# A change to a kernel

A Trainium2 kernel in raw Bass. Each change is traced through the code before it is run; then its result is given, and at the end why.

## The inputs

From the reference program:

~~~python
D_MODEL = 2048
BATCH = 1
SEQ = 128
DEPTH = 2
DEC_BATCH = 1
DEC_SEQ = 128
PAST_LEN = 128
GRID_W = 64
ROPE_THETA = 10000.0
Q_BLOCK = 128
EPS = 1e-6
HEAD_DIM = 128
N_EVEN = (DEPTH + 1) // 2
N_ODD = DEPTH // 2
DA_HEADS = 8
DA_SUB = HEAD_DIM // 2
GQ_HEADS = 8
GQ_KV_HEADS = 2
GQ_REP = GQ_HEADS // GQ_KV_HEADS
ML_HEADS = 8
ML_DK = 128
ML_DV = 128
ML_CHUNK = 64
ML_CONV = 3
MLA_HEADS = 8
MLA_Q_RANK = 512
MLA_KV_RANK = 256
MLA_NOPE = 128
MLA_ROPE = 64
MLA_V = 128
D_FF = 5632
FFN_CONV = 3
EVEN_WIDTHS = (DA_HEADS * HEAD_DIM, DA_HEADS * HEAD_DIM, DA_HEADS * HEAD_DIM,
               GQ_HEADS * HEAD_DIM, GQ_KV_HEADS * HEAD_DIM, GQ_KV_HEADS * HEAD_DIM)
ODD_WIDTHS = (ML_HEADS * ML_DK, ML_HEADS * ML_DK, ML_HEADS * ML_DV, ML_HEADS * ML_DV,
              4 * ML_HEADS, MLA_Q_RANK, MLA_KV_RANK, MLA_ROPE)
EVEN_IN = sum(EVEN_WIDTHS)
ODD_IN = sum(ODD_WIDTHS)
EVEN_MIX = DA_HEADS * HEAD_DIM + GQ_HEADS * HEAD_DIM
~~~

The reference program's inputs, by name, type and shape:

~~~text
x_prompt: float32 [1, 128, 2048]
x_sample: float32 [1, 128, 2048]
cache_da_k: float32 [1, 1, 8, 2, 128, 64]
cache_da_v: float32 [1, 1, 8, 128, 128]
cache_gq_k: float32 [1, 1, 2, 128, 128]
cache_gq_v: float32 [1, 1, 2, 128, 128]
cache_mla_ckv: float32 [1, 1, 128, 256]
cache_mla_kpe: float32 [1, 1, 128, 64]
state_ml_C: float32 [1, 1, 2, 8, 128, 128]
state_ml_n: float32 [1, 1, 2, 8, 128]
state_ml_m: float32 [1, 1, 2, 8]
c: float32 [1, 2048]
c_ctx: float32 [2048]
norm1_g: float32 [2, 2048]
norm2_g: float32 [2, 2048]
w_mod: float32 [2, 2048, 12288]
b_mod: float32 [2, 12288]
even_w_in: float32 [1, 2048, 4608]
even_w_out: float32 [1, 2048, 2048]
da_lambda: float32 [1, 4, 64]
da_subln_g: float32 [1, 128]
gq_q_norm_g: float32 [1, 128]
gq_k_norm_g: float32 [1, 128]
odd_w_in: float32 [1, 2048, 4960]
odd_w_out: float32 [1, 2048, 2048]
ml_conv_w: float32 [1, 3, 2048]
ml_conv_b: float32 [1, 2048]
ml_gate_b: float32 [1, 32]
ml_norm_g: float32 [1, 128]
mla_q_norm_g: float32 [1, 512]
mla_w_uq: float32 [1, 512, 1536]
mla_kv_norm_g: float32 [1, 256]
mla_w_ukv: float32 [1, 256, 2048]
ffn_w_up: float32 [2, 2048, 11264]
ffn_conv_w: float32 [2, 3, 11264]
ffn_conv_b: float32 [2, 11264]
ffn_w_down: float32 [2, 5632, 2048]
final_norm_g: float32 [2048]
~~~

## The kernel

This version passes the check below. Parts that the changes do not touch are left out, as marked.

~~~python
from contextlib import ExitStack
import concourse.bass as bass
import numpy as np
from concourse import mybir
F32 = mybir.dt.float32
F32R = mybir.dt.float32r
ALU = mybir.AluOpType
ACT = mybir.ActivationFunctionType
X_AXIS = mybir.AxisListType.X
P = 128
D = 2048
KD = D // P
T = 128
NT = 2 * T
DEPTH = 2
# ... lines 16 to 19 left out
SUB = 64
# ... lines 21 to 26 left out
LAM_INIT = 0.8 - 0.6
MASKED = -1.0e30
RAW = 8
SPLIT = 4
CHUNKS = 2
SLABW = 512
GROUP = SLABW // P
MOD_SLABS = KD // CHUNKS
BATCH = 4
LEAD_COLUMNS = 48
PAIR = 2
MOD_GROUPS = 6 * D // SLABW
MOD_BANK, SPREAD_BANK, SUM_BANK = 4, 6, 7
# ... lines 40 to 45 left out
NCONST = 1441
QUAD = 32
# ... lines 48 to 84 left out
PCOL = {}
_at = 0
for _name, _rows in PARAMS:
    PCOL[_name] = _at
    _at += _rows
NPAR = _at
# ... lines 91 to 128 left out
        self.sem, self.base = sem, 0
    def at(self, n):
        return self.base + n
    def advance(self, n):
        self.base += n
def wait(eng, sem, value):
    if not isinstance(value, int) or value > 0:
        eng.wait_ge(sem, value)
# ... lines 137 to 142 left out
        own = [("own", g, k) for g in range(groups) for k in range(per_group)]
        mod = [("mod", g, k) for g in range(mods) for k in range(MOD_SLABS)]
        self.paired = bool(own and mod)
        self.seq = [] if self.paired else own + mod
# ... lines 147 to 157 left out
        self.next = None
    def own(self, i, o):
        return self.own0 + i * len(self.own_at) + o
# ... lines 161 to 181 left out
    own = group = mod = half = 0
    held = [0] * RAW
    for n, ph in enumerate(phases):
        ph.own0, ph.group0, ph.mod0, ph.half0 = own, group, mod, half
# ... lines 186 to 193 left out
        ph.next = phases[n + 1] if n + 1 < len(phases) else None
# ... lines 195 to 198 left out
    for at, (f, i, s) in enumerate(line):
        held = holds[s % RAW]
# ... lines 201 to 217 left out
    first = [(f, i, s, after) for freed, at, f, i, s, after in due if freed < 0]
    for freed, at, f, i, s, after in due:
# ... lines 220 to 237 left out
def trunk(nc, ins, outs):
    ctx = ExitStack()
    with ctx:
        def sb(name, shape, dt=F32, scope=ctx):
            return scope.enter_context(nc.sbuf_tensor(name, shape, dt))
        def tally(name):
            return Tally(ctx.enter_context(nc.semaphore(name)))
# ... lines 245 to 248 left out
        const = sb("const", [P, NCONST])
        par = sb("par", [P, NPAR])
        mod = sb("mod", [P, DEPTH, 6 * KD, 2])
        norm_gain = sb("norm_gain", [P, DEPTH, 2, KD, 2])
        cond = sb("cond", [P, KD, QUAD + 2])
        mod_rows = sb("mod_rows", [P, SLABW])
        mod_sums = sb("mod_sums", [P, GROUP, 2 * PAIR])
        lam = sb("lam", [P, 1])
        sums = sb("sums", [P, NT])
        rt = sb("rt", [P, 2])
        spare = sb("spare", [P, 1])
        lead = sb("lead", [P, LEAD_COLUMNS])
# ... lines 261 to 266 stand in the diff
        hi_done = tally("hi_done")
        lo_done = tally("lo_done")
        slab_used = tally("slab_used")
# ... lines 270 to 272 left out
        summed = tally("summed")
# ... lines 274 to 289 left out
        mod_done = tally("mod_done")
# ... lines 291 to 295 left out
        small_in = tally("small_in")
        tokens_in = tally("tokens_in")
        lam_in = tally("lam_in")
        state_in = tally("state_in")
        pool_step = tally("pool_step")
        stored = tally("stored")
        pe_step = tally("pe_step")
        act_step = tally("act_step")
        dve_step = tally("dve_step")
        def one(n):
            return n if isinstance(n, int) else bass.ds(n, 1)
# ... lines 307 to 363 left out
        def sp_first(sp):
            for f, i, s, after in first_loads:
                load_slab(sp, f, i, s, after)
        def sp_stream(sp, f):
            def body(i, first, last):
                n = 0 if first else f.iters - 1 if last else 1
                for g, m, s, after in f.loads.get(n, []):
                    if g is f and not first and not last:
                        load_slab(sp, f, i + (m - n), s, held_before(f, i + (m - n), s))
                    else:
                        load_slab(sp, g, m, s, after)
            rolled(sp, f.iters, body)
# ... lines 376 to 389 left out
        def split_stream(eng, f, split, places, also=None, left=(), beside=None, held=None):
            owns = len(f.own_at)
            def body(i, first, last):
                for s, (kind, g, k) in enumerate(f.seq):
                    run_pieces(f, places, i, s, first, left)
                    if kind == "mod":
                        continue
                    if beside and first:
                        beside(eng, f.own_at.index(s))
                    ahead = f.own_at.index(s) + SPLIT
                    if ahead < owns:
                        due = f, i, ahead
                    elif not last:
                        due = f, i + 1, ahead - owns
                    else:
                        due = f.next, 0, ahead - owns
                    if held is not None and last and s == f.slabs - 1:
                        held.append(lambda due=due: split(eng, *due))
                    elif due[0] is not None:
                        split(eng, *due)
                        if also:
                            also(eng, *due)
            rolled(eng, f.iters, body)
            return left_over(f, places)
        def placed(f, pieces, mod_pieces, beside=()):
            return [(end + d, piece, g)
                    for ends, all_ in ((f.ends, pieces), (f.mod_ends, mod_pieces))
                    for g, end in enumerate(ends) for d, piece in enumerate(all_) if piece is not None
                    ] + [(f.slabs - MOD_SLABS, piece, 0) for piece in beside if f.mods and not f.groups]
        def run_pieces(f, places, i, s, first, left=()):
# ... lines 420 to 431 left out
        def product_stream(pe, f, slab_products, left, beside=None, mod_steps=()):
            places = placed(f, [], [None, None, lambda i, p: turn_mod(pe, f, i, p)],
                            [lambda i, p, one=one: one(pe) for one in mod_steps])
            def body(i, first, last):
                for s, (kind, g, k) in enumerate(f.seq):
# ... lines 437 to 439 left out
                    else:
                        o = f.own_at.index(s)
                        pe.wait_ge(lo_done.sem, f.own(i, o) + 1)
                        if k == 0:
                            out = 2 * (f.group(i, g) - 1)
                            wait(pe, summed.sem, out - 1 if f.by_halves else out)
                        if f.by_halves:
                            products = slab_products(i, o, g, k, out if k == 0 else 0)
                        else:
                            products = slab_products(i, o, g, k)
                        products.then_inc(slab_used.sem, 1)
                    run_pieces(f, places, i, s, first, left)
                    if beside and first and kind == "own":
                        beside(pe, o)
            rolled(pe, f.iters, body)
# ... lines 455 to 460 stand in the diff
            for c in range(CHUNKS):
                n = CHUNKS * k + c
                quad = QUAD * (n % QUADS)
                mm = pe.matmul(banks[quad:quad + QUAD, f.mod_bank(p), :], cond[:, n, columns], raw[:, s % RAW, c, :],
                               start=n < QUADS and not second, stop=n >= KD - QUADS and bool(second))
            return mm
        def copy_mod_rows(act, f, i, p):
            n = f.pair(i, p)
            act.wait_ge(mod_used.sem, f.mod_slab(i, MOD_SLABS * (PAIR * p + PAIR - 1) + MOD_SLABS - 1) + 1)
            wait(act, rows_turned.sem, n)
            act.activation(mod_rows[:], banks[:, f.mod_bank(p), :], ACT.Copy).then_inc(rows_out.sem, 1)
        def turn_mod(pe, f, i, p):
            n = f.pair(i, p)
            if f.mod0 == 0 and p == 0:
                pe.wait_ge(tokens_in.sem, 32)
            pe.wait_ge(rows_out.sem, n + 1)
            for t in range(GROUP):
                mm = pe.transpose(banks[:, f.mod_bank(p), P * t:P * t + P], mod_rows[:, P * t:P * t + P], ident)
# ... lines 479 to 484 stand in the diff
            columns = mod.rearrange("p l t c -> p (l t) c")
            quads = banks[:, f.mod_bank(p), :].rearrange("p (t q s) -> p t s q", t=GROUP, q=QUADS)
            wait(dve, mod_done.sem, n)
            dve.tensor_reduce(mod_sums[:], quads[:, :, 0:2 * PAIR], X_AXIS, ALU.add).then_inc(mod_summed.sem, 1)
            dve.wait_ge(mod_summed.sem, n + 1)
            tiles = tiles_at(tile, GROUP * PAIR)
            dve.tensor_tensor(columns[:, tiles, :].rearrange("p (v t) c -> p v t c", v=PAIR),
                              mod_sums[:].rearrange("p t (v c) -> p v t c", v=PAIR),
                              over(bias[:, tiles].rearrange("p (v t) -> p v t", v=PAIR), 2), ALU.add
                              ).then_inc(mod_done.sem, 1)
# ... lines 495 to 503 left out
        def tile_products(pe, slot, first_bank, moving, start, stop, out, more):
# ... lines 505 to 516 left out
            for c in range(CHUNKS):
                if c and more:
                    more(pe)
                for t in range(GROUP):
                    if c == 0 and t == GROUP // 2:
                        wait(pe, summed.sem, out)
                    mm = tile_chunk(t, c)
            return mm
        def split_products(pe, f, operand, ready, left, beside=None, mod_steps=()):
            def one(i, o, g, k, out):
                more = ready(i, o)
                return tile_products(pe, o % SPLIT, f.first_bank(g), operand(o, k), k == 0, k == f.per_group - 1, out, more)
            return product_stream(pe, f, one, left, beside, mod_steps)
        with ExitStack() as scope:
            lam_rows = sb("lam_rows", [P, 4 * SUB], scope=scope)
# ... lines 532 to 571 stand in the diff
        A, V, E = act_step, dve_step, pe_step
        PARTS, LEAD = KD // CHUNKS, 3
        def inverse_norm():
# ... lines 575 to 588 left out
            def on_dve(dve):
                dve.wait_ge(norm_summed.sem, norm_summed.at(1))
                dve.tensor_scalar(rt[:].unsqueeze(2), banks[:, SUM_BANK, 0:4].rearrange("p (s n) -> p s n", s=2)[:, :, 0:1],
                                  1.0 / D, EPS, ALU.mult, ALU.add).then_inc(norm_mean.sem, 1)
# ... lines 593 to 596 left out
        def norm_over():
            for t in (norm_summed, norm_mean, norm_root, norm_inv, norm_spread):
                t.advance(1)
# ... lines 600 to 605 stand in the diff
            sum_pe, sum_act, sum_dve = inverse_norm()
            spans = [(c, c + 1) for c in range(CHUNKS)] + [(CHUNKS * b, CHUNKS * b + CHUNKS) for b in range(1, PARTS)]
# ... lines 608 to 624 left out
            def low(dve, b):
                dve.wait_ge(xs_hi.sem, xs_hi.at(b + 1))
                dve.tensor_tensor(xs[:, tiles(b), NT:2 * NT], h[:, tiles(b)], xs[:, tiles(b), 0:NT].bitcast(F32),
                                  ALU.subtract).then_inc(xs_lo.sem, 1)
            def on_act(act):
                if not spread:
                    sum_act(act)
                for b in range(lead):
                    modulate(act, b)
                    if between and b >= CHUNKS - 1:
                        between[0](act, b - CHUNKS + 1)
# ... lines 636 to 642 stand in the diff
                for b in range(lead):
                    multiply(dve, b)
# ... lines 645 to 651 left out
            def act_at(act, o):
                if o + lead < parts:
                    modulate(act, o + lead)
            def dve_at(dve, o):
# ... lines 656 to 659 left out
            def ready(pe, k):
                pe.wait_ge(xs_lo.sem, xs_lo.at(k + CHUNKS if k else 1))
# ... lines 662 to 668 left out
        def project(phases, operands, act_pieces, dve_pieces, moving=(None, None, None, None), products=None,
                    before=None, beside=None, start=0, mod_beside=()):
            before = before or {}
            beside = beside or {}
            def steps(n, name):
                given = [b[name] for b in (before if n == start else {}, beside.get(n, {})) if name in b]
                if not given:
                    return None
                def all_steps(eng, o):
                    for one in given:
                        one(eng, o)
                return all_steps
            def ahead(name, eng):
                if name in before:
                    before[name](eng)
            def ready(pe, f, i, o):
                kind, g, k = f.seq[f.own_at[o]]
                more = None
                if "ready" in before and f is phases[start] and isinstance(i, int) and i == 0 and g == 0:
                    before["ready"](pe, k)
                    if k == 0:
                        more = before.get("rest")
                for n, b in beside.items():
                    if f is phases[n] and "ready" in b:
                        b["ready"](pe, g, k)
                if f is moving[0]:
                    moving[3](pe, f, i, o)
                return more
            def also(split_moving):
                def split_if_due(eng, f, i, s):
                    if f is moving[0]:
                        split_moving(eng, f, i, s)
                return split_if_due if moving[0] is not None else None
            def bound(eng, f, pieces):
# ... lines 703 to 779 stand in the diff
                before["over"]()
        def group_used(f, i, g):
            return f.own(i, f.per_group * (g + 1) - 1) + 1
# ... lines 783 to 797 left out
        def square_half(act, sq, q, n, first=0, back=0):
# ... lines 799 to 803 left out
        def fold_half(dve, sq, q, n, back=0):
            dve.wait_ge(squared.sem, squared.at(2 * q + n + 1 - back))
            a, b = sq[:, 2 * n], sq[:, 2 * n + 1]
            if q == 0 and n == 0:
                dve.tensor_tensor(sums[:], a, b, ALU.add).then_inc(folded.sem, 1)
                return
            dve.tensor_tensor(a, a, b, ALU.add).then_inc(paired.sem, 1)
# ... lines 811 to 820 stand in the diff
                two = tb[:, 2 * n:2 * n + 2].rearrange("p t (s n) -> p t s n", s=2)
                made = banks[:, f.first_bank(g) + n, :].rearrange("p (t s n) -> p t s n", t=2, s=2)
                dve.tensor_tensor(two, made, over(gate[:, tiles, :], T), ALU.mult).then_inc(summed.sem, 1)
                dve.wait_ge(summed.sem, 2 * f.group(i, g) + n + 1)
                dve.tensor_tensor(x[:, tiles], x[:, tiles], tb[:, 2 * n:2 * n + 2], ALU.add).then_inc(resid.sem, 1)
            def add(dve, f, i, g):
# ... lines 827 to 837 left out
        def convolution(u, y, weight, bias, count, y_free):
            def take(act, f, i, g):
                wait(act, tap[2].sem, tap[2].at(count(f, i, g)))
# ... lines 841 to 863 left out
        def ffn(l):
            ups, down = [ph["up", l]], ph["down", l]
            with ExitStack() as scope:
# ... lines 867 to 880 left out
                def silu(act, f, i, g):
                    if g == 0:
                        act.wait_ge(tap[2].sem, tap[2].at(f.group(i, g) - ups[0].group0 + 1))
                        act.activation(y[:, 0], y[:, 0], ACT.Silu).then_inc(silu_done.sem, 1)
# ... lines 885 to 890 left out
                act_pieces, dve_pieces = convolution(u, y, weight, column(bias_col),
# ... lines 892 to 896 left out
                def moving_hi(act, f, i, s):
                    if s < f.per_group and isinstance(i, int) and i == 0:
                        act.wait_ge(act_done.sem, act_done.at(chunk0(s) // GROUP + 1))
                    act.activation(xs[:, slot_of(s), 0:NT], acts[:, chunk0(s):chunk0(s) + CHUNKS], ACT.Copy
                                   ).then_inc(mov_hi.sem, 1)
                def moving_lo(dve, f, i, s):
                    dve.wait_ge(mov_hi.sem, mov_hi.at(i * f.slabs + s + 1))
# ... lines 904 to 910 stand in the diff
                        [[*dve_pieces, multiply]] * len(ups) + [dve_resid],
                        moving=(down, moving_hi, moving_lo,
                                lambda pe, f, i, s: pe.wait_ge(mov_lo.sem, mov_lo.at(i * f.slabs + s + 1))),
                        before=norm_before(l, 1, xs, acts[:, 0:KD]))
# ... lines 915 to 933 left out
        kv_out = tally("kv_out")
# ... lines 935 to 944 left out
        misc_done = tally("misc_done")
# ... lines 946 to 954 left out
        def even_layer(l):
            QA, KA, VA, QB, KB, VB = 0, 8, 16, 24, 32, 34
            VA_P, VB_P, VA_S, VB_S = 0, 8, 10, 18
# ... lines 958 to 960 left out
            with ExitStack() as scope:
# ... lines 962 to 964 left out
                turned = sb("turned0", [P, 20, P], scope=scope)
# ... lines 966 to 1005 left out
                GQ = 2 * 3
# ... lines 1007 to 1309 left out
                def on_pool(pool):
# ... lines 1311 to 1333 left out
                    pool.dma_start(outs["new_da_v"], turned[:, VA_P:VA_P + 8]).then_inc(kv_out.sem, 16)
                    pool.dma_start(outs["new_gq_v"], turned[:, VB_P:VB_P + 2]).then_inc(kv_out.sem, 16)
                    pool.wait_ge(kv_out.sem, kv_out.at(48))
                sum_pe, sum_act, sum_dve = inverse_norm()
# ... lines 1338 to 1341 left out
                def first_folds(dve):
                    for q in range(KD // GROUP):
                        for n in range(2):
                            fold_half(dve, first_sq, q, n, back=8)
# ... lines 1346 to 1353 stand in the diff
                         lambda s, k: xs[:, CHUNKS * k:CHUNKS * k + CHUNKS]],
                        [[], [copy_out(qkv, EVEN_ORDER)], b_act, a_act], [[], [], b_dve, a_dve],
                        before=dict(norm, pool=on_pool, act_first=first_squares, dve_first=first_folds), start=1,
                        beside={1: beside_at(0),
                                2: dict(beside_at(IN_SLABS), ready=lambda pe, g, k: mix_split(pe, g, 4 + k)),
# ... lines 1359 to 1373 left out
        def mlstm(kq, prj, sc, turned, m_end, mix):
            R = 2 * HEADS
            with ExitStack() as scope:
                ee = sb("ee", [P, 4 * HEADS, T], scope=scope)
                va = sb("va", [P, R, P + 1], scope=scope)
                c0 = sb("c0", [P, R, P + 1], scope=scope)
                k_tok = sb("k_tok", [P, HEADS, P], scope=scope)
# ... lines 1381 to 1386 stand in the diff
                        sp.dma_start(c0[:], ins["state"]).then_inc(small_in.sem, 16)
                        sp.dma_start(outs["new_ml_m"], m_end[0:HEADS], allow_slow_non_contiguous=True
                                     ).then_inc(stored.sem, 16)
                        sp.wait_ge(stored.sem, stored.at(16))
                    @block.gpsimd
                    def _(pool):
                        pool.memset(va[:, :, P:P + 1], 1.0)
                    @block.scalar
                    def _(act):
                        for b in range(6):
                            act.wait_ge(E.sem, E.at(1 + b))
                            dst = va[:, 4 * b:4 * b + 4, 0:P] if b < 4 else k_tok[:, 4 * b - R:4 * b - R + 4]
                            act.activation(dst, banks[:, 1 + b, :].rearrange("p (n t) -> p n t", t=P), ACT.Copy)
                    @block.tensor
                    def _(pe):
                        tiles = [prj[:, VM + h, T * s:T * s + T] for s in range(2) for h in range(HEADS)]
                        tiles += [kq[:, HEADS + h, 0:T] for h in range(HEADS)]
                        for n, tile in enumerate(tiles):
                            tr = pe.transpose(banks[:, 1 + n // 4, P * (n % 4):P * (n % 4) + P], tile, ident)
                            if n % 4 == 3:
                                tr.then_inc(E.sem, 1)
# ... lines 1408 to 1413 left out
                    def _(sp):
                        sp.wait_ge(small_in.sem, small_in.at(16))
# ... lines 1416 to 1439 left out
                    def _(act):
                        for j in range(8):
                            act.wait_ge(V.sem, V.at(1 + j))
                            act.activation(ee[:, 4 * j:4 * j + 4], ee[:, 4 * j:4 * j + 4], ACT.Exp).then_inc(A.sem, 1)
# ... lines 1444 to 1471 left out
                    def _(pe):
                        for n in range(4):
                            d, s = divmod(n, 2)
                            wait(pe, V.sem, V.at(3 * (n - 2) + 3) if n >= 2 else 0)
                            for h in range(HEADS):
                                out = pair_banks(n)[:, h, 0:P + 1]
                                mm = pe.matmul(out, ee[:, R * d + HEADS * s + h], va[:, HEADS * s + h],
                                               start=True, stop=s == 0)
                                if s == 1:
                                    mm = pe.matmul(out, qa[:, HEADS * d + h], c0[:, HEADS * d + h],
                                                   start=False, stop=True)
                            mm.then_inc(E.sem, 1)
                    @block.scalar
                    def _(act):
                        act.activation(prj[:, OM:OM + HEADS], prj[:, OM:OM + HEADS], ACT.Sigmoid)
                        for n in range(4):
                            act.wait_ge(E.sem, E.at(n + 1))
                            if n >= 2:
                                act.wait_ge(V.sem, V.at(3 * (n - 2) + 3))
                            act.activation(den[:, n % 2].unsqueeze(2), pair_banks(n)[:, :, P:P + 1], ACT.Abs
                                           ).then_inc(A.sem, 1)
# ... lines 1493 to 1518 left out
                    def _(sp):
                        for d in range(2):
                            sp.wait_ge(V.sem, V.at(7 + d))
                            sp.dma_start(outs["new_state"][:, HEADS * d:HEADS * d + HEADS],
                                         new_c[:, HEADS * d:HEADS * d + HEADS]).then_inc(stored.sem, 16)
                        sp.wait_ge(stored.sem, stored.at(32))
# ... lines 1525 to 1550 left out
                    def _(act):
                        act.activation(qa[:], hbuf, ACT.Square).then_inc(A.sem, 1)
                        act.wait_ge(V.sem, V.at(4))
                        r = den[:].rearrange("p a b -> p (a b)")
                        act.activation(r, r, ACT.Sqrt).then_inc(A.sem, 1)
                    @block.tensor
                    def _(pe):
                        for d in range(2):
                            pe.wait_ge(V.sem, V.at(d + 1))
                            for h in range(HEADS):
                                mm = pe.matmul(pair_banks(d)[:, h, 0:P + 1], kw[:, HEADS * d + h], va[:, h],
                                               start=True, stop=True)
                            mm.then_inc(E.sem, 1)
                        pe.wait_ge(V.sem, V.at(6))
                        for b in range(4):
                            if b == 0:
                                pe.wait_ge(V.sem, V.at(7))
                            for m in range(4):
                                tr = pe.transpose(banks[:, b, P * m:P * m + P], hbuf[:, 4 * b + m], ident)
                            tr.then_inc(E.sem, 1)
# ... lines 1571 to 1574 left out
        def latent_and_out(l, lat, mix):
# ... lines 1576 to 1578 left out
            UKV, OUT_A, OUT_B = 8, 12, 28
            SCALE = (NOPE + SUB) ** -0.5
            with ExitStack() as scope:
# ... lines 1582 to 1801 left out
                def beside_at(first, **more):
                    def act_at(act, o):
                        act_steps(act, first + o)
                        mix_high(act, first + o)
                    def dve_at(dve, o):
# ... lines 1807 to 1809 left out
                def on_sp(sp):
                    sp.dma_start(cached[:], ins["ckv_cache"]).then_inc(small_in.sem, 16)
                    sp.dma_start(kp[:, NT:KEYS], ins["kpe_cache"]).then_inc(small_in.sem, 16)
                def on_pool(pool):
                    pool.dma_start(outs["new_mla_ckv"], lat[:, KV - QD:KV - QD + 2, 0:T]).then_inc(kv_out.sem, 16)
                    pool.dma_start(outs["new_mla_kpe"], lat[0:SUB, PE_T - QD, 0:T]).then_inc(kv_out.sem, 16)
                    pool.wait_ge(kv_out.sem, kv_out.at(32))
                def on_act(act):
                    act.activation(cq[:, :, 0:NT], lat[:, 0:4], ACT.Copy).then_inc(latent_hi.sem, 1)
                    act.activation(ckv_hi[:, :, 0:NT], lat[:, KV - QD:KV - QD + 2], ACT.Copy)
                    act.wait_ge(small_in.sem, small_in.at(32))
                    act.activation(ckv_hi[:, :, NT:KEYS], cached[:], ACT.Copy).then_inc(latent_hi.sem, 1)
                def on_dve(dve):
                    dve.wait_ge(latent_hi.sem, latent_hi.at(1))
                    dve.tensor_tensor(cq[:, :, NT:2 * NT], lat[:, 0:4], cq[:, :, 0:NT].bitcast(F32),
                                      ALU.subtract).then_inc(latent_lo.sem, 1)
                    dve.tensor_copy(kp[:, 0:NT], lat[0:SUB, PE_T - QD])
                    dve.wait_ge(latent_hi.sem, latent_hi.at(2))
                    dve.tensor_tensor(ckv_lo[:, :, 0:NT], lat[:, KV - QD:KV - QD + 2], ckv_hi[:, :, 0:NT].bitcast(F32),
# ... lines 1829 to 1837 stand in the diff
                        [[uq_copy], [ukv_keys], a_act, b_act], [[], [ukv_values], a_dve, b_dve],
                        products=[uq_products, ukv_products, None, None],
                        before=dict(sp=on_sp, pool=on_pool, act=on_act, dve=on_dve),
                        beside={0: beside_at(0), 1: beside_at(UKV), 2: beside_at(OUT_A, ready=out_a_ready),
                                3: beside_at(OUT_B, ready=lambda pe, g, k: mix_split(pe, g, 4 + k))})
# ... lines 1843 to 1848 stand in the diff
                    lat = sb("lat", [P, 7, NT], scope=scope)
                    with ExitStack() as rec:
# ... lines 1851 to 1857 left out
                        with ExitStack() as inner:
# ... lines 1859 to 2044 left out
                            beside_vo = dict(
                                pe_at=step_of({7: gate_products, 14: gate_turns, 19: latent_sums, 26: kpe_products}),
                                act_at=step_of({9: gate_exponentials, 12: gate_weights, 16: gate_columns, 17: latent_squares,
                                                21: latent_roots}),
                                dve_at=step_of({6: gate_bias, 8: gate_logs, 10: gate_scans, 20: latent_means,
# ... lines 2050 to 2052 left out
                            act_pieces, dve_pieces = convolution(u, y, weight, column(PCOL["ml_conv_b"]), count,
                                                                 y_free)
                            project([ft, fq, ph["odd_vo"]],
                                    [lambda s, k: xs[:, CHUNKS * k:CHUNKS * k + CHUNKS]] * 3,
                                    [[tail_copy], [*act_pieces, None, None, None, silu], [copy_out(prj)]],
                                    [[], dve_pieces, []],
                                    products=[tail_products, None, None],
                                    before=norm, beside={2: beside_vo})
# ... lines 2061 to 2066 stand in the diff
        odd_layer(1)
        with ExitStack() as scope:
# ... lines 2069 to 2095 stand in the diff
          "odd_w_out", "ml_conv_w", "ml_conv_b", "ml_gate_b", "ml_norm_g", "mla_q_norm_g", "mla_w_uq",
          "mla_kv_norm_g", "mla_w_ukv", "ffn_w_up", "ffn_conv_w", "ffn_conv_b", "ffn_w_down", "final_norm_g")
OUTPUTS = (("y", (P, KD, NT)), ("new_da_k", (P, HEADS, T)), ("new_da_v", (T, HEADS, P)),
# ... lines 2099 to 2109 left out
def kernel(**inputs):
# ... lines 2111 to 2113 left out
    arrays, ins, outs = {}, {}, {}
    given = {name: np.ascontiguousarray(inputs[name]) for name in INPUTS}
    for name, a in laid_out(given).items():
        arrays[f"in_{name}"] = a
        ins[name] = nc.dram_tensor(f"in_{name}", a.shape, mybir.dt.from_np(a.dtype), kind="ExternalInput").ap()
    for name, shape in OUTPUTS:
        outs[name] = nc.dram_tensor(f"out_{name}", shape, F32, kind="ExternalOutput").ap()
# ... lines 2121 to 2123 left out
~~~

## The check

Each version is built for the chip and then run in the instruction-level simulator with its race detector on. The run must end, and the outputs must be finite and agree with the reference within bounds. A version can fail by a data race, a semaphore race, a deadlock, NaN or inf, wrong values, a read of memory that it has not written, or a refusal by the build. The simulator fills memory that was never written with NaN and refuses most reads of bytes that still belong to an earlier tile.

## Change 1, to the kernel above

~~~diff
--- before.py
+++ after.py
@@ -261,6 +261,8 @@
         gate_b = sb("gate_b", [4 * HEADS, 1])
         m0 = sb("m0", [2 * HEADS, 2])
         banks = ctx.enter_context(nc.psum_tensor("banks", [P, 8, 512], F32))
+        part = ctx.enter_context(ExitStack())
+        block = part.enter_context(nc.Block())
         ident = const[:, C_IDENT:C_IDENT + P]
         ones = const[:, C_ONES:C_ONES + P]
         landed = [tally(f"landed{s}") for s in range(RAW)]
@@ -455,6 +457,8 @@
             return left_over(f, places)
         def mod_products(pe, f, i, s, j, k):
             p, second = j // PAIR, j % PAIR
+            if k == 0 and j == 0 and f.mod0 == 0:
+                pe.wait_ge(act_step.sem, 1)
             if k == 0 and not second:
                 wait(pe, mod_done.sem, f.pair(i, p) - (1 if f.two_banks else 0))
             columns = slice(2 - 2 * second, 2 - 2 * second + QUAD)
@@ -479,6 +483,8 @@
             mm.then_inc(rows_turned.sem, 1)
         def add_mod_bias(dve, f, i, p):
             n = f.pair(i, p)
+            if f.mod0 == 0 and p == 0:
+                dve.wait_ge(small_in.sem, 16)
             dve.wait_ge(rows_turned.sem, n + 1)
             tile = GROUP * PAIR * n
             bias = par[:, PCOL["b_mod"]:PCOL["b_mod"] + DEPTH * 6 * KD]
@@ -532,40 +538,39 @@
             lam_prod = sb("lam_prod", [P, 2 * SUB], scope=scope)
             lam_sum = sb("lam_sum", [P, 2], scope=scope)
             first = ph[order[0]]
-            with nc.Block() as block:
-                @block.sync
-                def _(sp):
-                    sp.dma_start(par[:], ins["params"]).then_inc(small_in.sem, 16)
-                    sp_first(sp)
-                @block.scalar
-                def _(act):
-                    act.dma_start(const[:], ins["constants"]).then_inc(tokens_in.sem, 16)
-                    act.dma_start(lam_rows[:], ins["da_lambda"].rearrange("a b c -> a (b c)")
-                                  .broadcast_to([P, 4 * SUB])).then_inc(lam_in.sem, 16)
-                    act.dma_start(x[:], ins["x"]).then_inc(tokens_in.sem, 16)
-                    act.dma_start(m0[:], ins["m0"]).then_inc(state_in.sem, 16)
-                    act.dma_start(gate_b[:], ins["gate_b"]).then_inc(state_in.sem, 16)
-                    act.wait_ge(small_in.sem, 16)
-                    act.wait_ge(dve_step.sem, 1)
-                    act.activation(cond[:, :, 2:4], par[:, PCOL["c_ctx"]:PCOL["c_ctx"] + 2 * KD]
-                                   .rearrange("p (s k) -> p k s", s=2), ACT.Silu).then_inc(act_step.sem, 1)
-                    act.wait_ge(dve_step.sem, 3)
-                    act.activation(lam_sum[:], lam_sum[:], ACT.Exp).then_inc(act_step.sem, 1)
-                @block.vector
-                def _(dve):
-                    dve.memset(cond[:], 0.0).then_inc(dve_step.sem, 1)
-                    dve.wait_ge(lam_in.sem, 16)
-                    lr = lam_rows[:].rearrange("p (a b c) -> p a b c", a=2, b=2)
-                    dve.tensor_tensor(lam_prod[:].rearrange("p (a c) -> p a c", a=2), lr[:, :, 0], lr[:, :, 1],
-                                      ALU.mult).then_inc(dve_step.sem, 1)
-                    dve.wait_ge(dve_step.sem, 2)
-                    dve.tensor_reduce(lam_sum[:], lam_prod[:].rearrange("p (a c) -> p a c", a=2), X_AXIS,
-                                      ALU.add).then_inc(dve_step.sem, 1)
-                    dve.wait_ge(act_step.sem, 2)
-                    dve.tensor_tensor(lam[:], lam_sum[:, 0:1], lam_sum[:, 1:2], ALU.subtract
-                                      ).then_inc(dve_step.sem, 1)
-                    dve.wait_ge(dve_step.sem, 4)
-                    dve.tensor_scalar(lam[:], lam[:], LAM_INIT, None, ALU.add).then_inc(dve_step.sem, 1)
+            @block.sync
+            def _(sp):
+                sp.dma_start(par[:], ins["params"]).then_inc(small_in.sem, 16)
+                sp_first(sp)
+            @block.scalar
+            def _(act):
+                act.dma_start(const[:], ins["constants"]).then_inc(tokens_in.sem, 16)
+                act.dma_start(lam_rows[:], ins["da_lambda"].rearrange("a b c -> a (b c)")
+                              .broadcast_to([P, 4 * SUB])).then_inc(lam_in.sem, 16)
+                act.dma_start(x[:], ins["x"]).then_inc(tokens_in.sem, 16)
+                act.dma_start(m0[:], ins["m0"]).then_inc(state_in.sem, 16)
+                act.dma_start(gate_b[:], ins["gate_b"]).then_inc(state_in.sem, 16)
+                act.wait_ge(small_in.sem, 16)
+                act.wait_ge(dve_step.sem, 1)
+                act.activation(cond[:, :, 2:4], par[:, PCOL["c_ctx"]:PCOL["c_ctx"] + 2 * KD]
+                               .rearrange("p (s k) -> p k s", s=2), ACT.Silu).then_inc(act_step.sem, 1)
+                act.wait_ge(dve_step.sem, 3)
+                act.activation(lam_sum[:], lam_sum[:], ACT.Exp).then_inc(act_step.sem, 1)
+            @block.vector
+            def _(dve):
+                dve.memset(cond[:], 0.0).then_inc(dve_step.sem, 1)
+                dve.wait_ge(lam_in.sem, 16)
+                lr = lam_rows[:].rearrange("p (a b c) -> p a b c", a=2, b=2)
+                dve.tensor_tensor(lam_prod[:].rearrange("p (a c) -> p a c", a=2), lr[:, :, 0], lr[:, :, 1],
+                                  ALU.mult).then_inc(dve_step.sem, 1)
+                dve.wait_ge(dve_step.sem, 2)
+                dve.tensor_reduce(lam_sum[:], lam_prod[:].rearrange("p (a c) -> p a c", a=2), X_AXIS,
+                                  ALU.add).then_inc(dve_step.sem, 1)
+                dve.wait_ge(act_step.sem, 2)
+                dve.tensor_tensor(lam[:], lam_sum[:, 0:1], lam_sum[:, 1:2], ALU.subtract
+                                  ).then_inc(dve_step.sem, 1)
+                dve.wait_ge(dve_step.sem, 4)
+                dve.tensor_scalar(lam[:], lam[:], LAM_INIT, None, ALU.add).then_inc(dve_step.sem, 1)
             small_in.advance(16)
             act_step.advance(2)
             dve_step.advance(5)
@@ -600,6 +605,8 @@
         def squares_over(passes=1):
             for t, n in ((resid, 8 * passes), (squared, 8), (paired, 7), (folded, 8)):
                 t.advance(n)
+        def pairs_for(l, vector):
+            return (l * 6 + vector + 1) * (KD // GROUP // PAIR)
         def norm_before(l, n, xs, h, spread=0, between=None):
             gains, gain = norm_gain[:, l, n], par[:, PCOL[f"norm{n + 1}_g"] + l * KD:PCOL[f"norm{n + 1}_g"] + (l + 1) * KD]
             shifts, scales = mod[:, l, 3 * n * KD:(3 * n + 1) * KD, :], mod[:, l, (3 * n + 1) * KD:(3 * n + 2) * KD, :]
@@ -636,7 +643,7 @@
                 for b in range(LEAD, SPLIT if between else 0):
                     between[0](act, b)
             def on_dve(dve):
-                wait(dve, mod_done.sem, spread)
+                dve.wait_ge(mod_done.sem, pairs_for(l, 3 * n + 1))
                 dve.scalar_tensor_tensor(gains, scales, 1.0, over(gain, 2), ALU.add, ALU.mult)
                 if not spread:
                     sum_dve(dve)
@@ -703,77 +710,76 @@
                 return [p and (lambda i, g, p=p: p(eng, f, i, g)) for p in pieces]
             def mod_steps(name):
                 return [one[name] for one in mod_beside]
-            with nc.Block() as block:
-                @block.sync
-                def _(sp):
-                    ahead("sp", sp)
-                    for f in phases:
-                        sp_stream(sp, f)
-                if "pool" in before:
-                    @block.gpsimd
-                    def _(pool):
-                        before["pool"](pool)
-                @block.scalar
-                def _(act):
-                    left, held = [], []
-                    hold = phases[-1].next is not None and phases[-1].seq[-1][0] == "own"
-                    for n, f in enumerate(phases):
-                        if n == 0 and "act_first" in before:
-                            before["act_first"](act)
-                        if n == start:
-                            for _, call in left:
-                                call()
-                            left = []
-                            ahead("act", act)
-                        left = split_stream(act, f, split_hi, placed(f, bound(act, f, act_pieces[n]), bound(act, f, [copy_mod_rows]),
-                                                              [lambda i, p, one=one: one(act) for one in mod_steps("act")]),
-                                            also=also(moving[1]),
-                                            left=left, beside=steps(n, "act_at"),
-                                            held=held if hold and f is phases[-1] else None)
-                    for _, call in left:
-                        call()
-                    for call in held:
-                        call()
-                @block.vector
-                def _(dve):
-                    left, held = [], []
-                    hold = phases[-1].next is not None and phases[-1].seq[-1][0] == "own"
-                    for n, f in enumerate(phases):
-                        if n == 0 and "dve_first" in before:
-                            before["dve_first"](dve)
-                        if n == start:
-                            for _, call in left:
-                                call()
-                            left = []
-                            ahead("dve", dve)
-                        left = split_stream(dve, f, split_lo, placed(f, bound(dve, f, dve_pieces[n]),
-                                                              bound(dve, f, [None, None, None, add_mod_bias]),
-                                                              [lambda i, p, one=one: one(dve) for one in mod_steps("dve")]),
-                                            also=also(moving[2]),
-                                            left=left, beside=steps(n, "dve_at"),
-                                            held=held if hold and f is phases[-1] else None)
-                    for _, call in left:
-                        call()
-                    for call in held:
-                        call()
-                @block.tensor
-                def _(pe):
-                    left = []
-                    for n, f in enumerate(phases):
-                        if n == start:
-                            for _, call in left:
-                                call()
-                            left = []
-                            ahead("pe", pe)
-                        own = products and products[n]
-                        if own:
-                            left = product_stream(pe, f, lambda i, s, g, k, f=f, own=own: own(pe, f, i, s, g, k), left,
-                                                  steps(n, "pe_at"), mod_steps("pe"))
-                        else:
-                            left = split_products(pe, f, operands[n], lambda i, o, f=f: ready(pe, f, i, o), left,
-                                                  steps(n, "pe_at"), mod_steps("pe"))
-                    for _, call in left:
-                        call()
+            @block.sync
+            def _(sp):
+                ahead("sp", sp)
+                for f in phases:
+                    sp_stream(sp, f)
+            if "pool" in before:
+                @block.gpsimd
+                def _(pool):
+                    before["pool"](pool)
+            @block.scalar
+            def _(act):
+                left, held = [], []
+                hold = phases[-1].next is not None and phases[-1].seq[-1][0] == "own"
+                for n, f in enumerate(phases):
+                    if n == 0 and "act_first" in before:
+                        before["act_first"](act)
+                    if n == start:
+                        for _, call in left:
+                            call()
+                        left = []
+                        ahead("act", act)
+                    left = split_stream(act, f, split_hi, placed(f, bound(act, f, act_pieces[n]), bound(act, f, [copy_mod_rows]),
+                                                          [lambda i, p, one=one: one(act) for one in mod_steps("act")]),
+                                        also=also(moving[1]),
+                                        left=left, beside=steps(n, "act_at"),
+                                        held=held if hold and f is phases[-1] else None)
+                for _, call in left:
+                    call()
+                for call in held:
+                    call()
+            @block.vector
+            def _(dve):
+                left, held = [], []
+                hold = phases[-1].next is not None and phases[-1].seq[-1][0] == "own"
+                for n, f in enumerate(phases):
+                    if n == 0 and "dve_first" in before:
+                        before["dve_first"](dve)
+                    if n == start:
+                        for _, call in left:
+                            call()
+                        left = []
+                        ahead("dve", dve)
+                    left = split_stream(dve, f, split_lo, placed(f, bound(dve, f, dve_pieces[n]),
+                                                          bound(dve, f, [None, None, None, add_mod_bias]),
+                                                          [lambda i, p, one=one: one(dve) for one in mod_steps("dve")]),
+                                        also=also(moving[2]),
+                                        left=left, beside=steps(n, "dve_at"),
+                                        held=held if hold and f is phases[-1] else None)
+                for _, call in left:
+                    call()
+                for call in held:
+                    call()
+            @block.tensor
+            def _(pe):
+                left = []
+                for n, f in enumerate(phases):
+                    if n == start:
+                        for _, call in left:
+                            call()
+                        left = []
+                        ahead("pe", pe)
+                    own = products and products[n]
+                    if own:
+                        left = product_stream(pe, f, lambda i, s, g, k, f=f, own=own: own(pe, f, i, s, g, k), left,
+                                              steps(n, "pe_at"), mod_steps("pe"))
+                    else:
+                        left = split_products(pe, f, operands[n], lambda i, o, f=f: ready(pe, f, i, o), left,
+                                              steps(n, "pe_at"), mod_steps("pe"))
+                for _, call in left:
+                    call()
             for counted, n in zip((A, V, E), before.get("steps", (0, 0, 0))):
                 counted.advance(n)
             if "over" in before:
@@ -811,10 +817,13 @@
             dve.wait_ge(paired.sem, paired.at(2 * q + n - (7 if back else 0)))
             dve.wait_ge(folded.sem, folded.at(2 * q + n - back))
             dve.tensor_tensor(sums[:], sums[:], a, ALU.add).then_inc(folded.sem, 1)
-        def residual_pieces(tb, sq, gate, first=0, last=True):
+        def residual_pieces(tb, sq, l, vector, first=0, last=True):
+            gate = mod[:, l, vector * KD:(vector + 1) * KD, :]
             def add_half(dve, f, i, g, n):
                 q = i * f.groups + g
                 products_done(dve, f, i, g, n)
+                if first + q == 0 and n == 0:
+                    dve.wait_ge(mod_done.sem, pairs_for(l, vector))
                 if first + q:
                     dve.wait_ge(resid.sem, resid.at(first + 2 * q + n - 1))
                 tiles = slice(GROUP * q + 2 * n, GROUP * q + 2 * n + 2)
@@ -904,7 +913,7 @@
                     dve.tensor_tensor(xs[:, slot_of(s), NT:2 * NT], acts[:, chunk0(s):chunk0(s) + CHUNKS],
                                       xs[:, slot_of(s), 0:NT].bitcast(F32), ALU.subtract).then_inc(mov_lo.sem, 1)
                 iters = sum(f.iters for f in ups)
-                act_resid, dve_resid = residual_pieces(tb, sq, mod[:, l, 5 * KD:6 * KD, :])
+                act_resid, dve_resid = residual_pieces(tb, sq, l, 5)
                 project([*ups, down], [lambda s, k: xs[:, CHUNKS * k:CHUNKS * k + CHUNKS]] * len(ups)
                         + [lambda s, k: xs[:, slot_of(s)]],
                         [[*act_pieces, None, None, None, silu]] * len(ups) + [act_resid],
@@ -1346,8 +1355,8 @@
                 squares_over()
                 norm = norm_before(l, 0, xs, qkv[:, 0:KD], spread=fm.mods // PAIR,
                                    between=(lambda act, b: split_hi(act, fe, 0, b), lambda dve, b: split_lo(dve, fe, 0, b)))
-                b_act, b_dve = residual_pieces(tb, sq, mod[:, l, 2 * KD:3 * KD, :], 0, False)
-                a_act, a_dve = residual_pieces(tb, sq, mod[:, l, 2 * KD:3 * KD, :], 8, True)
+                b_act, b_dve = residual_pieces(tb, sq, l, 2, 0, False)
+                a_act, a_dve = residual_pieces(tb, sq, l, 2, 8, True)
                 project([fm, fe, fb, fa],
                         [None, lambda s, k: xs[:, CHUNKS * k:CHUNKS * k + CHUNKS],
                          lambda s, k: xs[:, HEADS + CHUNKS * k:HEADS + CHUNKS * k + CHUNKS],
@@ -1381,6 +1390,7 @@
                 qa = sb("qa", [P, R, T], scope=scope)
                 den = sb("den", [P, 2, HEADS], scope=scope)
                 hbuf = mix[:, HEADS:2 * HEADS].rearrange("p a (b t) -> p (a b) t", t=T)
+                part.close()
                 with nc.Block() as block:
                     @block.sync
                     def _(sp):
@@ -1829,9 +1839,8 @@
                                       ALU.subtract)
                     dve.tensor_tensor(ckv_lo[:, :, NT:KEYS], cached[:], ckv_hi[:, :, NT:KEYS].bitcast(F32),
                                       ALU.subtract).then_inc(latent_lo.sem, 1)
-                gate = mod[:, l, 2 * KD:3 * KD, :]
-                a_act, a_dve = residual_pieces(tb, sq, gate, 0, False)
-                b_act, b_dve = residual_pieces(tb, sq, gate, 8, True)
+                a_act, a_dve = residual_pieces(tb, sq, l, 2, 0, False)
+                b_act, b_dve = residual_pieces(tb, sq, l, 2, 8, True)
                 project([fq, fkv, fa, fb],
                         [None, None, lambda s, k: xs_a[:, CHUNKS * k:CHUNKS * k + CHUNKS],
                          lambda s, k: xs_b[:, CHUNKS * k:CHUNKS * k + CHUNKS]],
@@ -1843,6 +1852,7 @@
             squares_over(2)
             small_in.advance(32)
         def odd_layer(l):
+            nonlocal block
             with ExitStack() as outer:
                 mix = sb("mix1", [P, 2 * HEADS, NT], scope=outer)
                 with ExitStack() as scope:
@@ -2061,6 +2071,7 @@
                             for t in (*tap, silu_done):
                                 t.advance(4)
                         mlstm(kq, prj, sc, turned, m_end, mix)
+                        block = part.enter_context(nc.Block())
                     latent_and_out(l, lat, mix)
             ffn(l)
         even_layer(0)
@@ -2069,27 +2080,26 @@
             y_out = sb("y_out", [P, KD, NT], scope=scope)
             g0 = PCOL["final_norm_g"]
             sum_pe, sum_act, sum_dve = inverse_norm()
-            with nc.Block() as block:
-                @block.sync
-                def _(sp):
-                    for b in range(4):
-                        sp.wait_ge(V.sem, V.at(1 + b))
-                        sp.dma_start(outs["y"][:, 4 * b:4 * b + 4], y_out[:, 4 * b:4 * b + 4]).then_inc(stored.sem, 16)
-                    sp.wait_ge(stored.sem, stored.at(64))
-                @block.scalar
-                def _(act):
-                    sum_act(act)
-                @block.vector
-                def _(dve):
-                    sum_dve(dve)
-                    for k in range(KD):
-                        st = dve.scalar_tensor_tensor(y_out[:, k], x[:, k], par[:, g0 + k:g0 + k + 1],
-                                                      banks[:, SPREAD_BANK, 0:NT], ALU.mult, ALU.mult)
-                        if k % 4 == 3:
-                            st.then_inc(V.sem, 1)
-                @block.tensor
-                def _(pe):
-                    sum_pe(pe)
+            @block.sync
+            def _(sp):
+                for b in range(4):
+                    sp.wait_ge(V.sem, V.at(1 + b))
+                    sp.dma_start(outs["y"][:, 4 * b:4 * b + 4], y_out[:, 4 * b:4 * b + 4]).then_inc(stored.sem, 16)
+                sp.wait_ge(stored.sem, stored.at(64))
+            @block.scalar
+            def _(act):
+                sum_act(act)
+            @block.vector
+            def _(dve):
+                sum_dve(dve)
+                for k in range(KD):
+                    st = dve.scalar_tensor_tensor(y_out[:, k], x[:, k], par[:, g0 + k:g0 + k + 1],
+                                                  banks[:, SPREAD_BANK, 0:NT], ALU.mult, ALU.mult)
+                    if k % 4 == 3:
+                        st.then_inc(V.sem, 1)
+            @block.tensor
+            def _(pe):
+                sum_pe(pe)
 INPUTS = ("x_prompt", "x_sample", "cache_da_k", "cache_da_v", "cache_gq_k", "cache_gq_v", "cache_mla_ckv",
           "cache_mla_kpe", "state_ml_C", "state_ml_n", "state_ml_m", "c", "c_ctx", "norm1_g", "norm2_g", "w_mod",
           "b_mod", "even_w_in", "even_w_out", "da_lambda", "da_subln_g", "gq_q_norm_g", "gq_k_norm_g", "odd_w_in",
~~~

### Trace

1. The hunks in order.
- Hunk 1 opens one `nc.Block()` in an `ExitStack` called `part`, after `banks`.
- Hunk 2: PE waits `act_step` ≥ 1 before the first modulation product.
- Hunk 3: DVE waits `small_in` ≥ 16 before the first `add_mod_bias`.
- Hunk 4: the setup block loses its own `with nc.Block()`.
- Hunk 5 adds `pairs_for`; hunk 6 makes `on_dve` wait `mod_done` for it.
- Hunk 7: `project` loses its own block.
- Hunks 8 to 10 and 12: `residual_pieces` takes `l, vector` and waits `mod_done` at its first piece.
- Hunk 11 closes `part` before the mlstm blocks; hunks 13 and 14 reopen it before `latent_and_out`, with `nonlocal block`.
- Hunk 15: the final norm loses its block.

2. Names. `block` is bound in `trunk` by hunk 1, and `project` reads it when called. `odd_layer` rebinds it under `nonlocal block`, and the mlstm blocks bind a local name. An `ExitStack` can be entered again after `close()`. Every printed `block` therefore resolves. Whether one block accepts several functions per engine is the builder's affair, and no printed line forbids it.

3. Is `cond` complete when PE first reads it? DVE's memset posts `dve_step` 1, ACT waits for it, and Silu posts `act_step` 1. The new wait on PE takes that value. All `act_step` increments come from ACT, and the first is Silu's. The chain orders both writers before PE: `pe.wait_ge(act_step.sem, 1)` closes it.

4. Is `par` read early? ACT waits `small_in` 16 before Silu. DVE waits 16 before the first bias read, and its gain reads come later on the same queue. A later `small_in` DMA that starts before params land could also satisfy that 16. The printed later users are the mlstm state load and `on_sp` in the latent phase, both far behind. How the even layer loads its caches lies in left-out lines, so nothing is charged here.

5. Does the `mod_done` arithmetic hold? KD // GROUP // PAIR = 16 // 4 // 2 = 2 pairs per vector. Each pair covers GROUP * PAIR = 8 tiles and each vector has 16. For l = 0, n = 0, vector 1 the wait is 2 * 2 = 4, so tiles 0 to 31 are ready: shift and scale. For the l = 0 gate, vector 2, it is 6; for n = 1 (vector 4), 10; for l = 1, vector 5, it is 24, which is all 48 groups. DVE both posts and waits. The passing program already had these values written before it read them, so the posts stand earlier on that queue and no self-wait is introduced.

6. `first + q == 0`: for `fa` in the even layer first = 8, so only `fb` waits, and it runs earlier. In the latent layer `a` has first = 0 and also runs first. In ffn only q = 0 waits. The guard resembles the `q == 0 and n == 0` already in `fold_half`. The counts close.

7. Which orderings did the removed blocks provide? The end of each block joined all engines, so an engine's trailing wait inside one `project` held everyone before the next. Two such trailing waits are printed: `pool.wait_ge(kv_out.sem, kv_out.at(48))` in the even layer and `pool.wait_ge(kv_out.sem, kv_out.at(32))` in the latent layer. After the change each holds only Pool's own queue.

8. The even layer. Pool sends `turned[:, VA_P:VA_P + 8]` and `turned[:, VB_P:VB_P + 2]` to DRAM. `turned0` belongs to the layer's `scope`, which closes before the following ffn opens its own. Its bytes go back to the allocator at that point. Its offset and ffn's full list are left out, so whether those bytes are reused is likely but not shown.

9. The latent layer gives a firmer case. `outer` allocates `mix1`, [P, 16, 256] fp32 = 16384 bytes per partition. `scope` then allocates `lat`, [P, 7, 256] fp32 = 7168 bytes. So `lat` sits at about 16 KiB to 23 KiB above the layer's base. Pool issues DMAs reading `lat[:, KV - QD:KV - QD + 2, 0:T]` and `lat[0:SUB, PE_T - QD, 0:T]`.

10. `ffn(l)` is called after `with ExitStack() as outer` ends, so its tensors start again at that base. `acts` alone needs D_FF = 5632 / 128 = 44 tiles of 1 KiB, about 44 KiB. `xs`, with both split halves of 256 columns for 16 tiles, needs 32 KiB. Stack-like allocation puts one of them over `lat`.

11. Does another chain order those DMA reads before the ffn writes? ACT and DVE reach the ffn through `resid`, `folded`, `norm_summed` and `norm_inv`, fed by DVE, ACT and PE. None of them takes an increment from `kv_out`. The `project` in ffn passes `before=norm_before(...)`, with no printed wait on `kv_out`. The Trainium skill's DMA page says the ordering an author has is the completion semaphore. Elapsed time across the fa and fb phases is not such an ordering.

12. The reads of `lat` by ACT and DVE are ordered: their split results feed the products whose residuals ffn's norm needs. Only the Pool DMA reads escape that chain.

13. Other overlays. `lam_rows`, `lam_prod` and `lam_sum` are freed, and even-layer tensors may take their bytes while DVE still reads `lam_sum`. ACT does not wait for `dve_step` 4 in any printed line. Offsets are left out, so this is a second candidate. For `y_out`, DVE writes after `sum_dve`, which follows all residual squares, so the compute side closes. The mlstm stores keep their real blocks.

14. PSUM across merged phases: `wait(pe, summed.sem, ...)` counts globally and guards product banks, and `mod_done` guards the modulation banks. The sum and spread banks depend partly on left-out lines. No conflict shows.

15. Weighing. The new waits for `cond`, `par` and `mod` are sound, and no cycle was found. What the block ends also gave, reuse of freed SBUF after a DMA store has read it, has no replacement in the printed lines. The forecast is a data race: `kv_out` stores reading `turned0` or `lat` against the next phase's writes to the same bytes, with the lambda scratch as a lesser candidate. The remaining doubt is a left-out wait or placement.

Verdict before the run: it fails with a data race (chance of passing: 30 in 100).

### Result

The version failed with a data race.

~~~text
RaceCondition: Single-core race (core 0)
WRITE(tb0) without proper synchronization with prior op READ(turned0) that updates kv_out to 32, but this WRITE only waited on kv_out >= 16. The prior op is SDMA packets on SWDGE queue 0 (qPoolDynamic) engines 0,1,2,3,4,5,6,7,8,9,10,11,12,13,14,15 (#5 on engine 0).
Prior Instruction I-755 :  PL DMACopy wait:S[misc_done]>=32 out=[dt.float32@out_new_da_v_set:[[1024, 128], [1, 1024]]] in=[dt.float32@turned0_set:[[2560, 128], [1, 1024]]] queue=qPoolDynamic mode=Copy oob_is_err=True cce_op=AluOpType.bypass single_packet=False ant_dge_precooked=False  update:S[kv_out]+=16
Current Instruction I-8118 : DVE TensorTensor wait:S[slab_used]>=302 out=[dt.float32@tb0_set+512:[[1024, 128], [1, 512]]] in=[dt.float32@banks_set+1536:[[4096, 128], [1, 512]], dt.float32@mod_set+164:[[384, 128], [1, 4], [0, 128]]] op=AluOpType.mult  update:S[summed]++1
~~~

## Trying a fix

Steps 7, 8 and 11 found it: I-755 reads `turned0` and takes `kv_out` to 32; DVE's I-8118 writes `tb0` knowing only 16. ACT and DVE need the full 48 before ffn reuses bytes; the `lat` stores of step 9 need 32 likewise.

~~~diff
--- before.py
+++ after.py
@@ -741,4 +741,5 @@
                 for call in held:
                     call()
+                ahead("stores_read", act)
             @block.vector
             def _(dve):
@@ -763,4 +764,5 @@
                 for call in held:
                     call()
+                ahead("stores_read", dve)
             @block.tensor
             def _(pe):
@@ -1363,5 +1365,6 @@
                          lambda s, k: xs[:, CHUNKS * k:CHUNKS * k + CHUNKS]],
                         [[], [copy_out(qkv, EVEN_ORDER)], b_act, a_act], [[], [], b_dve, a_dve],
-                        before=dict(norm, pool=on_pool, act_first=first_squares, dve_first=first_folds), start=1,
+                        before=dict(norm, pool=on_pool, act_first=first_squares, dve_first=first_folds,
+                                    stores_read=lambda eng: eng.wait_ge(kv_out.sem, kv_out.at(48))), start=1,
                         beside={1: beside_at(0),
                                 2: dict(beside_at(IN_SLABS), ready=lambda pe, g, k: mix_split(pe, g, 4 + k)),
@@ -1847,5 +1850,6 @@
                         [[uq_copy], [ukv_keys], a_act, b_act], [[], [ukv_values], a_dve, b_dve],
                         products=[uq_products, ukv_products, None, None],
-                        before=dict(sp=on_sp, pool=on_pool, act=on_act, dve=on_dve),
+                        before=dict(sp=on_sp, pool=on_pool, act=on_act, dve=on_dve,
+                                    stores_read=lambda eng: eng.wait_ge(kv_out.sem, kv_out.at(32))),
                         beside={0: beside_at(0), 1: beside_at(UKV), 2: beside_at(OUT_A, ready=out_a_ready),
                                 3: beside_at(OUT_B, ready=lambda pe, g, k: mix_split(pe, g, 4 + k))})
~~~

ACT and DVE, the engines that write SBUF in ffn, now wait for every `kv_out` store before leaving each layer. Pool issues the latent stores after its own wait for 48, so no uncounted increment races, and no store needs work queued behind the new waits. The remaining risk is a second overlay that this race hid, in a later layer or on a queue whose lines are left out. Chance of passing: 72 in 100.

The patched version passed the check.

The run confirms that the `kv_out` waits cure the reported race; the patched version was not run on a chip. The second `stores_read` reuses Pool's own `kv_out.at(32)`, but the `lat` overlay was never reported, so that half is not proven alone. Neither is the ACT wait. The try named ACT and DVE as the writers of SBUF in `ffn`; SP's slab loads write SBUF there too, but into slab buffers already in use before the even layer. Given up: ACT and DVE can no longer begin the `ffn` norm while these stores are in flight. The rest of the change stays.

## Why change 1 failed

Before the change, the end of the block in `project` joined all engines, so Pool's trailing `kv_out` wait held everyone before any engine could write the bytes that the even layer's `scope` gave back; after it, that wait held Pool alone. Deciding rule, from the Trainium skill's DMA page: the completion semaphore is the ordering available. The chip lacks the order too, so bytes that `add_half` wrote could reach `new_da_v` there; whether they would was not tried.

The trace in hindsight. Steps 7 and 8 decided it and hold. Recounted figures stand: 4, 6, 10 and 24 pairs; `lat` 7168 bytes; `mix1` 16384 bytes.

Step 9 called `lat` "a firmer case"; the run reported `turned0` first. Steps 8 and 10 rested on left-out placement; the message settles the former. Step 11 asked about `lat`; for `turned0` the message shows that DVE's write knew `kv_out` only to 16, short of what was needed.

Step 13's lambda scratch is untouched by the patch, and the patched version passed.

To carry over. When separate blocks are merged into one, list each engine's trailing wait that the block end spread to the others, and find which chain of waits now carries each DMA's completion semaphore to the next conflicting use of its bytes.
